# A change to a kernel

A Trainium2 kernel in raw Bass for eight cores. Each change is traced through the code before it is run; then its result is given, and at the end why.

## The inputs

From the reference program:

~~~python
D_MODEL = 1024
BATCH = 8
SEQ = 2048
DEPTH = 2
DEC_BATCH = 128
DEC_SEQ = 8
PAST_LEN = 2048
PAGE_SIZE = 128
N_A = DEPTH // 2
N_B = DEPTH - N_A
MIX_WIDTH = D_MODEL
TOK_WIDTH = MIX_WIDTH // 2
MEM_WIDTH = MIX_WIDTH - TOK_WIDTH
POOL_WINDOWS = (2, 4, 8, 16)
N_POOL_GROUPS = len(POOL_WINDOWS)
POOL_GROUP = TOK_WIDTH // N_POOL_GROUPS
POOL_STATE = max(POOL_WINDOWS) - 1
FOX_HEAD_DIM = 64
FOX_HEADS = TOK_WIDTH // FOX_HEAD_DIM
MEM_HEADS = 4
MEM_HEAD_DIM = MEM_WIDTH // MEM_HEADS
N_MEM = 256
D_FF = -(-8 * D_MODEL // (3 * 256)) * 256
QBLOCK = 128
EPS = 1e-6
FGATE_BIAS = 3.0
def setup_inputs(seed: int = 0) -> dict:
    key = jax.random.key(seed)
    ks = iter(jax.random.split(key, 40))
    nrm = lambda shape, s=1.0: jax.random.normal(next(ks), shape, jnp.float32) * s
    gain = lambda shape: 1.0 + 0.1 * jax.random.normal(next(ks), shape, jnp.float32)
    n_pages = PAST_LEN // PAGE_SIZE
    n_phys = -(-5 * DEC_BATCH * n_pages // 4)
    page_table = jax.random.permutation(next(ks), n_phys)[:DEC_BATCH * n_pages]
    page_table = page_table.reshape(DEC_BATCH, n_pages).astype(jnp.int32)
    return {
        "x_prompt": nrm((BATCH, SEQ, D_MODEL)),
        "x_sample": nrm((DEC_BATCH, DEC_SEQ, D_MODEL)),
        "cache_mem_k": nrm((DEPTH, DEC_BATCH, N_MEM, MEM_HEADS, MEM_HEAD_DIM)),
        "cache_mem_v": nrm((DEPTH, DEC_BATCH, N_MEM, MEM_HEADS, MEM_HEAD_DIM)),
        "state_pool": nrm((N_A, DEC_BATCH, POOL_STATE, TOK_WIDTH)),
        "cache_k": nrm((n_phys, PAGE_SIZE, FOX_HEADS, FOX_HEAD_DIM)),
        "cache_v": nrm((n_phys, PAGE_SIZE, FOX_HEADS, FOX_HEAD_DIM)),
        "cache_logf": jax.nn.log_sigmoid(FGATE_BIAS + nrm((n_phys, PAGE_SIZE, FOX_HEADS))),
        "page_table": page_table,
        "mem_prompt": nrm((BATCH, N_MEM, D_MODEL)),
        "g_mix": gain((DEPTH, D_MODEL)),
        "w_in": nrm((DEPTH, D_MODEL, MIX_WIDTH), D_MODEL ** -0.5),
        "w_out": nrm((DEPTH, MIX_WIDTH, D_MODEL), MIX_WIDTH ** -0.5),
        "g_ffn": gain((DEPTH, D_MODEL)),
        "w_gu": nrm((DEPTH, D_MODEL, 2 * D_FF), D_MODEL ** -0.5),
        "w_down": nrm((DEPTH, D_FF, D_MODEL), D_FF ** -0.5),
        "g_mem": gain((DEPTH, D_MODEL)),
        "w_mem_kv": nrm((DEPTH, D_MODEL, 2 * MEM_WIDTH), D_MODEL ** -0.5),
        "g_mem_q": gain((DEPTH, MEM_HEAD_DIM)),
        "g_mem_k": gain((DEPTH, MEM_HEAD_DIM)),
        "w_pool": nrm((N_A, N_POOL_GROUPS, POOL_GROUP, POOL_GROUP), POOL_GROUP ** -0.5),
        "pool_scale": gain((N_A, TOK_WIDTH)),
        "g_kv": gain((D_MODEL,)),
        "w_kv": nrm((D_MODEL, 2 * TOK_WIDTH), D_MODEL ** -0.5),
        "g_fox_k": gain((FOX_HEAD_DIM,)),
        "w_fg": nrm((D_MODEL, FOX_HEADS), D_MODEL ** -0.5),
        "b_fg": FGATE_BIAS + nrm((FOX_HEADS,), 0.1),
        "g_fox_q": gain((N_B, FOX_HEAD_DIM)),
    }
~~~

## The kernel

This version passes the check below. Parts that the changes do not touch are left out, as marked.

~~~python
import numpy as np
from collections import Counter
import concourse.bass as bass
import concourse.mybir as mybir
from concourse.bass_utils import run_bass_kernel_spmd
F32 = mybir.dt.float32
BF16 = mybir.dt.bfloat16
I32 = mybir.dt.int32
AF = mybir.ActivationFunctionType
ALU = mybir.AluOpType
AX = mybir.AxisListType
D = 1024
# ... lines 13 to 22 left out
NMEM = 256
EPS = 1e-6
TILES = [(0, 512), (512, 512), (1024, 512), (1536, 512), (2048, 128)]
NT = len(TILES)
ORDER = (4, 0, 1, 2, 3)
GROUPS = [(0, 4), (4, 4), (8, 4), (12, 4), (16, 4), (20, 2)]
RSQ128 = 1.0 / float(np.sqrt(128.0))
V_GMIX, V_GFFN, V_GMEM, V_GKV, V_GMQ, V_PSC, V_GFQ, V_GFK, V_BFG, NV, V_GMK, NVALL = 0, 16, 32, 48, 56, 58, 62, 64, 128, 136, 136, 392
# ... lines 31 to 33 left out
class Banks:
    def __init__(self, nc):
        self.t = [nc.alloc_psum_tensor("bank%d" % i, [128, 512], F32) for i in range(8)]
        self.full = [nc.alloc_semaphore("full%d" % i) for i in range(8)]
        self.free = [nc.alloc_semaphore("free%d" % i) for i in range(8)]
        self.nf = [0] * 8
# ... lines 40 to 42 left out
    def take(self, key, ring=(0, 1, 2, 3, 4, 5, 6), fills=1):
        b = ring[self.turn[ring] % len(ring)]
        self.turn[ring] += 1
        u = Use()
        u.t, u.full, u.free, u.nf, u.n = self.t[b], self.full[b], self.free[b], self.nf[b], self.n[b]
        self.nf[b] += fills
        self.n[b] += 1
        assert key not in self.use
        self.use[key] = u
        return u
# ... lines 53 to 57 left out
    def alloc(self, name, shape, dt):
        nbytes = int(np.prod(shape[1:])) * mybir.dt.size(dt)
        assert self.p + nbytes <= self.hi, (name, self.p, nbytes, self.hi)
        t = self.nc.alloc_sbuf_tensor_at(name, list(shape), dt, offset=self.p)
        self.p = (self.p + nbytes + 31) // 32 * 32
        return t
def build_program(nphys=NPHYS):
# ... lines 65 to 102 left out
    ps = Banks(nc)
# ... lines 104 to 113 left out
    hT = [fx.alloc("hT%d" % i, [128, 8, n], F32) for i, (_, n) in enumerate(TILES)]
# ... lines 115 to 118 left out
    ones_b = cb[:, 128:256]
# ... lines 120 to 125 left out
    ar = region(MK1, 4096)
    mkT = [None, ar.alloc("mkT1", [128, 4, NMEM], BF16)]
    mvb = [None, ar.alloc("mvb1", [128, 2, 512], BF16)]
    ar = region(KV0, 33024)
# ... lines 130 to 135 left out
    m_w = region(WIN1, 16384).alloc("m_w", [128, 8, D], BF16)
    p_wout = region(WIN1, 16384).alloc("p_wout", [128, 8, D], BF16)
    ar = region(STG, 45056)
# ... lines 139 to 148 left out
    mkT[0] = ar.alloc("mkT0", [128, 4, NMEM], BF16)
    mvb[0] = ar.alloc("mvb0", [128, 2, 512], BF16)
# ... lines 151 to 154 left out
    ar = Arena(nc, R + STG + 51200, RTOP)
# ... lines 156 to 168 left out
    ar = Arena(nc, early, RTOP)
# ... lines 170 to 175 left out
    ar = region(STG + 45056, 6144)
    sq = [ar.alloc("sq%d" % i, [128, 512], BF16) for i in range(2)]
    rs = [ar.alloc("rs%d" % i, [128, 512], F32) for i in range(2)]
    ar = region(KV0, 33024)
    wgu = [ar.alloc("wgu%d" % i, [128, 8, 2, 256], BF16) for i in range(3)]
    wdn = [None, ar.alloc("wdn1", [128, 4, D], BF16)]
    wdn[0] = region(STG, 8192).alloc("wdn0", [128, 4, D], BF16)
    xn = [None] * NT
    ar = region(STG + 16384, 28672)
    for i in (0, 1, 2, 4):
        xn[i] = ar.alloc("xn%d" % i, [128, 8, TILES[i][1]], BF16)
    ar = Arena(nc, R + STG + 51200, RTOP)
# ... lines 188 to 190 left out
    ar = region(STG + 16384, 24576)
    ystg = [ar.alloc("ystg%d" % i, [128, 1024], F32) for i in range(4)]
    ar = region(KV0, 33024)
    KTp = [ar.alloc("KTp%d" % i, [128, 4, 512], BF16) for i in range(4)]
    Vp = [ar.alloc("Vp%d" % i, [128, 4, 8, 65], BF16) for i in range(4)]
    ar = region(WIN1, 16384)
    f_win = ar.alloc("f_win", [128, 8, D], BF16)
    ar = region(WIN1, 16384)
    f_wout = ar.alloc("f_wout", [128, 8, D], BF16)
    ar = region(STG, 45056)
    wkv = ar.alloc("wkv", [128, 8, D], BF16)
    Xb1 = ar.alloc("Xb1", [128, 8, 512], BF16)
    k_sq = ar.alloc("k_sq", [128, 512], F32)
    k_kb = ar.alloc("k_kb", [128, 512], BF16)
    k_sv = [ar.alloc("k_sv%d" % i, [128, 512], F32) for i in range(2)]
    k_sk = [ar.alloc("k_sk%d" % i, [128, 512], F32) for i in range(2)]
    k_sm = [ar.alloc("k_sm%d" % i, [128, 24], F32) for i in range(2)]
# ... lines 208 to 214 stand in the diff
    qz = [region(MK1, 4096).alloc("qz0", [128, 4, 512], BF16), ar.alloc("qz1", [128, 4, 512], BF16)]
    biasJ = [ar.alloc("biasJ%d" % i, [128, 16, 8], F32) for i in range(2)]
    f_sm = [ar.alloc("f_sm%d" % i, [128, 4], F32) for i in range(2)]
    assert SMP >= STG + 51200
    ar = Arena(nc, R + SMP, RTOP)
    Kg = [ar.alloc("Kg%d" % j, [128, 2, 512], BF16) for j in range(4)]
    Vg = [ar.alloc("Vg%d" % j, [128, 2, 512], BF16) for j in range(4)]
    KTg = ar.alloc("KTg", [128, 4, 2, 128], BF16)
    Qs = ar.alloc("Qs", [128, 8, NSAMP], BF16)
    Q.append(Qs)
# ... lines 225 to 247 left out
    d_ko, d_vo = [sem("d_ko%d" % i) for i in range(2)], [sem("d_vo%d" % i) for i in range(2)]
# ... lines 249 to 258 left out
    s_rsM, s_rsX, s_rsD = sem("s_rsM"), sem("s_rsX"), sem("s_rsD")
    s_rs = sem("s_rs")
# ... lines 261 to 266 left out
    s_xn = sem("s_xn")
# ... lines 268 to 293 left out
    XL = [(xs[:, :], hT[4], 0)] + [(memp[mc * 128:(mc + 1) * 128, :], mT, mc) for mc in range(2)] + [(spool, None, 0)]
    XQ = {4: [0]}
    for i in range(4):
        XQ[i] = list(range(len(XL), len(XL) + 4))
        XL += [(xp[TILES[i][0] + tcn * 128:TILES[i][0] + (tcn + 1) * 128, :], hT[i], tcn) for tcn in range(4)]
# ... lines 299 to 304 left out
    def vcol(c):
        return vecs[:, c:c + 1]
    def bfv(t):
        return t[:, :].bitcast(BF16)
    NORMS = [("mix0", i) for i in ORDER] + [("ffn0", i) for i in range(NT)] + [("kv", 4), ("kv", 0)]
    NORMS += [("kv", i) for i in (1, 2, 3)] + [("mix1", i) for i in range(4)] + [("ffn1", i) for i in range(NT)]
    NIDX = {k: q for q, k in enumerate(NORMS)}
    GCOL = {"mix0": V_GMIX, "mix1": V_GMIX + 8, "ffn0": V_GFFN, "ffn1": V_GFFN + 8, "kv": V_GKV}
    CO = (4, 5, 6, 7, 0, 1, 2, 3)
    FFN_AFTER = {(0, 0): [("pl", 3, 3)], (0, 1): [("pl", 3, 3)], (0, 2): [("op", 0, 4, 7)], (0, 3): [("op", 0, 4, 7)], (0, 4): [("op", 0, 4, 7)],
                 (1, 0): [("op", 1, 2, 7)], (1, 1): [("op", 1, 3, 7)], (1, 2): [("op", 1, 3, 7)], (1, 3): [("op", 1, 4, 7)], (1, 4): [("op", 1, 3, 7)]}
    RSU, RSQ, XB = [], {}, {}
    def rs_use(key, kind, arg):
        RSQ[key] = len(RSU)
        RSU.append((kind, arg))
    XN = len([k for k in NORMS if k[0] == "mix0"]) * 8
    for k in NORMS[NT:]:
        XB[k] = XN
        XN += 16 if k == ("kv", 4) else 8
    for i in ORDER:
        for c in range(4, 8):
            rs_use(("h", 0, i, c), "b", ("ip", 0, i, c))
    for i in range(NT):
        rs_use(("ffn0", i), "x", XB[("ffn0", i)] + 8)
    for k in (("kv", 4), ("kv", 0)):
        rs_use(k, "x", XB[k] + (16 if k[1] == 4 else 8))
    for c in CO:
        rs_use(("h", 1, 4, c), "b", ("ip", 1, 4, c))
    for i in (1, 2, 3):
# ... lines 334 to 345 stand in the diff
    for ti, i in enumerate(ORDER):
        n += 4
        for g in range(4):
            n += 3 if i == 0 else 1
            ZE[("y", i, g)] = n
            ZP[(i, g)] = 6 * ti + (1, 3, 6, 6)[g]
        n += 4 if i >= 3 else 1
        ZE[("edge", i)] = n
# ... lines 354 to 380 left out
    for J in range(4):
        for hh in range(8):
            FQ[(J, hh)] = n
            n += 4 * J + 4
            BLK += [(J, hh, kc) for kc in range(4 * J + 4)]
    NBLK = len(BLK)
    def last_hT(stage, i):
        if stage == "ffn0":
            return ps[("op", 0, i, 7)]
        if stage in ("kv", "mix1"):
# ... lines 391 to 394 left out
    def tensor_program(e):
        cnt = Counter()
        Z0, N0, G0, KT0, SN0 = (0, 1), (3,), (2, 4, 7), (5,), (6,)
        def load_chunk(q):
            e.wait_ge(d_stg[q % 3], 16 * STGN[q])
            for half in range(2):
                u = ps.take(("x", q, half), G0)
# ... lines 402 to 407 left out
        def load_spool():
            e.wait_ge(d_spool, 32)
            for hb in range(2):
                u = ps.take(("sp", hb), G0)
# ... lines 412 to 416 left out
        def norm_sum(key, n, kk, ring=(4,)):
            u = ps.take(("nrm",) + key, ring, fills=0) if kk == 0 else ps[("nrm",) + key]
            if kk == 0 and u.n:
                e.wait_ge(u.free, u.n)
            k = cnt["sq"]
            cnt["sq"] += 1
            NS[key] = k + 1
            e.wait_ge(s_sq, k + 1)
            e.matmul(u.t[:, 0:n], lhsT=ones_b, rhs=sq[k % 2][:, 0:n], start=(kk == 0), stop=(kk == 7)).then_inc(s_nmm, 1)
        def head_sum(stage, i, n, c, ring=(3,)):
            u = ps.take(("nrm", stage, i, c), ring, fills=0)
            if u.n:
                e.wait_ge(u.free, u.n)
            k = cnt["sq"]
            cnt["sq"] += 1
            NS[(stage, i, c)] = k + 1
            e.wait_ge(s_sq, k + 1)
            e.matmul(u.t[:, 0:n], lhsT=bd_b if c < 4 else ones_b, rhs=sq[k % 2][:, 0:n], start=True, stop=True).then_inc(s_nmm, 1)
# ... lines 435 to 454 left out
        def project(key, n, wt, X, ring):
            u = ps.take(key, ring)
            if u.n:
                e.wait_ge(u.free, u.n)
            c = key[-1]
            for kk in range(8):
                mm = e.matmul(u.t[:, 0:n], lhsT=wt[:, kk, c * 128:(c + 1) * 128], rhs=X[:, kk, 0:n], start=(kk == 0), stop=(kk == 7))
            mm.then_inc(u.full, 1)
# ... lines 463 to 469 left out
        def mem_scores(i, h):
            w = ps[("ip", 0, i, 4 + h)]
            e.wait_ge(w.free, w.n + 1)
            for mc in range(2):
# ... lines 474 to 476 left out
                e.matmul(u.t[:, :], lhsT=mkT[0][:, h, mc * 128:(mc + 1) * 128], rhs=p_qm[:, h, :], start=True, stop=True).then_inc(u.full, 1)
# ... lines 478 to 592 left out
        def tile(ti):
            i = ORDER[ti]
            n = TILES[i][1]
            e.wait_ge(s_xn, 8 * (ti + 1))
# ... lines 597 to 630 left out
        def ffn(l):
            blk = 0
            for gi, (j0, nj) in enumerate(GROUPS):
                for jb in range(nj // 2):
# ... lines 635 to 637 left out
                    for i in range(NT):
                        n = TILES[i][1]
                        if blk == 0:
                            e.wait_ge(s_xn, XB[("ffn%d" % l, i)] + 8)
# ... lines 642 to 667 left out
        def slot(k):
            if 0 <= k - 2 < NST:
                values(k - 2)
            if sc_used(k):
                u = ps.take("sc", SCB, fills=0) if SCP[k] == 1 else ps["sc"]
                if SCP[k] == 1:
                    e.wait_ge(u.free, u.n)
                else:
                    e.wait_ge(s_sc, SC[("begin", k)])
                if k - 1 < NST:
                    mm = scores(k - 1, u)
                if k >= 3 and LAST[k - 3]:
                    w = ps[("so", k - 3 - STEPS[k - 3][2])]
                    e.wait_ge(w.free, w.n + 1)
                    mm = e.transpose(bfv(u.t)[:, 512:640], On[NLAST[k - 3] % 2][:, :], ident_b)
                mm.then_inc(s_scp, 1)
            if k < NST:
                e.wait_ge(d_Kg[k % 4], 16 * (k // 4 + 1))
                u = ps.take(("kt", k), KTB)
                if u.n:
                    e.wait_ge(u.free, u.n)
                for c in range(4):
                    for r in range(2):
                        o = (c * 2 + r) * 128
                        mm = e.transpose(bfv(u.t)[:, o:o + 128], Kg[k % 4][:, r, c * 128:(c + 1) * 128], ident_b)
                mm.then_inc(u.full, 1)
# ... lines 694 to 713 left out
        def values(k):
# ... lines 715 to 730 left out
            if LAST[k]:
                if kind == "f":
# ... lines 733 to 736 left out
                    e.matmul(u.t[:, 128:129], lhsT=Pn[:, :, :].rearrange("p c q -> p (c q)"), rhs=ones_b[:, 0:1],
                             start=False, stop=True, skip_group_check=True).then_inc(s_son, 1)
        def kv_chunk(q, X, cs):
            for what in range(3):
                u = ps.take(("kv", q, what), (what,))
                if u.n:
                    e.wait_ge(u.free, u.n)
                for kk in range(8):
                    if what < 2:
                        mm = e.matmul(u.t[:, :], lhsT=X[:, kk, cs], rhs=wkv[:, kk, what * 512:(what + 1) * 512], start=(kk == 0), stop=(kk == 7))
# ... lines 747 to 749 left out
        def kv_transpose(q):
            u = ps.take(("kvt", q), (3,))
# ... lines 752 to 757 left out
        def keys_and_values():
            for kk in range(8):
                norm_sum(("kv", 4), NSAMP, kk)
            for kk in range(8):
                norm_sum(("kv", 0), 512, kk)
            e.wait_ge(d_win[1], 32)
            e.wait_ge(d_cb, 32)
            e.wait_ge(s_xn, XB[("kv", 4)] + 16)
            for m, c in enumerate(CO):
                project(("ip", 1, 4, c), NSAMP, f_win, Xb[1][:, :, 128:256], (0, 1, 2))
                if m:
                    head_sum("mix1", 4, NSAMP, CO[m - 1])
            head_sum("mix1", 4, NSAMP, CO[7])
            e.wait_ge(d_wkv, 32)
            e.wait_ge(d_wfg, 16)
            kv_chunk(0, Xb[1], slice(0, 128))
            kv_transpose(0)
            u = ps.take(("lfc", 4), (2,))
# ... lines 776 to 780 left out
            for i in range(4):
                X = Xb[i % 2]
                nxt = ("kv", i + 1) if i < 3 else ("mix1", 0)
                e.wait_ge(s_xn, XB[("kv", i)] + 8)
                for tcn in range(4):
# ... lines 786 to 789 left out
                    if tcn < 2:
                        for kk in range(4 * tcn, 4 * tcn + 4):
                            norm_sum(nxt, 512, kk)
                    slot(2 * gc)
                    slot(2 * gc + 1)
            kv_transpose(16)
        def log_forgets():
            u = ps.take(("lfc", 0), (3,))
            if u.n:
                e.wait_ge(u.free, u.n)
            e.wait_ge(s_lfd, 2)
            for dd in range(16):
                mm = e.matmul(u.t[:, dd * 8:128], lhsT=cst[:, C_UT:C_UT + 128] if dd == 0 else ones_f,
                              rhs=lf_all[:, 0:16 - dd, :].rearrange("p g h -> p (g h)"), start=(dd == 0), stop=(dd == 15), skip_group_check=True)
            mm.then_inc(u.full, 1)
        def log_forget_ends():
            w = ps[("lfc", 0)]
            u = ps.take(("lfe", 0), (3,))
            if u.n:
# ... lines 809 to 855 stand in the diff
            c = hd // 2
            nq0 = max(0, kc - 4 * J) * 128
            u = ps.take(("fs", x), SR)
            if u.n:
                e.wait_ge(u.free, u.n)
            if kc == 0:
                e.wait_ge(s_qz, 2 + J * 8 + hd + 1)
            e.matmul(u.t[:, nq0:512], lhsT=KTp[kc // 4][:, c, (kc % 4) * 128:(kc % 4 + 1) * 128], rhs=qz[hd % 2][:, c, nq0:512],
                     start=True, stop=True).then_inc(u.full, 1)
        def fox_values(x):
            J, hd, kc = BLK[x]
            nq0 = max(0, kc - 4 * J)
            acc = ps.take(("fa", J, hd), AR, fills=0) if kc == 0 else ps[("fa", J, hd)]
# ... lines 869 to 878 left out
        def fox_transpose(J, half):
            u = ps.take(("ot", J, half), SR)
# ... lines 881 to 889 left out
        def fox_out(J, c):
            if c == 0:
                e.wait_ge(d_wout[1], 32)
                for w in (ps[("ot", J, 0)], ps[("ot", J, 1)], ps[("mN", 1, J, 3)]):
                    e.wait_ge(w.free, w.n + 1)
            project(("op", 1, J, c), 512, f_wout, Q[J], SR)
        def attention():
            fox_scores(0)
            fox_scores(1)
            for x in range(NBLK):
# ... lines 900 to 903 left out
                if x % 4 == 1:
                    slot(64 + x // 4)
# ... lines 906 to 912 left out
            for c in range(8):
                if c < 3:
                    slot(144 + c)
                fox_out(3, c)
                norm_sum(("ffn1", 0), 512, c)
            w = ps["sc"]
            e.wait_ge(w.free, w.n + 1)
            for c in range(8):
                project(("op", 1, 4, c), NSAMP, f_wout, Qs, SR)
                norm_sum(("ffn1", 1), 512, c)
        def write_y():
            q = 0
            for i, (c0, n) in enumerate(TILES):
                w = last_hT("y", i)
                e.wait_ge(w.free, w.n + 1)
                for tcn in range(n // 128):
                    for half in range(2):
                        u = ps.take(("y", q, half))
# ... lines 931 to 943 left out
    def scalar_program(e):
        cnt = Counter()
        def square(src, n):
            k = cnt["sq"]
            cnt["sq"] += 1
            if k >= 2:
                e.wait_ge(s_nmm, k - 1)
            e.activation(out=sq[k % 2][:, 0:n], in_=src, func=AF.Square).then_inc(s_sq, 1)
        def rstd(key, n, dim, buf, done):
            u = ps[("nrm",) + key]
            e.wait_ge(s_nmm, NS[key])
            e.activation(out=buf[:, 0:n], in_=u.t[:, 0:n], func=AF.Ln, scale=1.0 / dim, bias=EPS).then_inc(u.free, 1)
            e.wait_ge(u.free, u.n + 1)
            e.activation(out=buf[:, 0:n], in_=buf[:, 0:n], func=AF.Exp, scale=-0.5).then_inc(done, 1)
        def rs_turn(key):
            r = RSQ[key]
            if r >= 2:
                kind, arg = RSU[r - 2]
                if kind == "x":
                    e.wait_ge(s_xn, arg)
                else:
                    w = ps[arg]
                    e.wait_ge(w.free, w.n + 1)
            return rs[r % 2]
        def norm_rs(stage, i):
            rstd((stage, i), TILES[i][1], float(D), rs_turn((stage, i)), s_rs)
# ... lines 970 to 1001 left out
        def mem_rs(l, mc):
            m = l * 2 + mc
            e.wait_ge(s_mk, 5 * m + 2)
            e.activation(out=m_sm[:, 4:8], in_=m_sm[:, 0:4], func=AF.Ln, scale=1.0 / 128, bias=EPS).then_inc(s_mka, 1)
            e.wait_ge(s_mka, 3 * m + 1)
            e.activation(out=m_sm[:, 8:12], in_=m_sm[:, 4:8], func=AF.Exp, scale=-0.5).then_inc(s_mka, 1)
# ... lines 1008 to 1014 left out
        def mem_probs(i, h):
# ... lines 1016 to 1020 left out
            for mc in range(2):
                u = ps[("ms", 0, i, h, mc)]
                e.wait_ge(u.full, u.nf + 1)
                e.activation(out=p_Pm[h % 2][:, mc, :], in_=u.t[:, :], func=AF.Exp, scale=RSQ128).then_inc(u.free, 1)
        def mem_den(i, h):
# ... lines 1026 to 1032 left out
            e.activation(out=rsD[:, :], in_=u.t[:, :], func=AF.Ln).then_inc(u.free, 1)
            e.wait_ge(u.free, u.n + 1)
            e.activation(out=rsD[:, :], in_=rsD[:, :], func=AF.Exp, scale=-1.0).then_inc(s_rsD, 1)
        def pool_scale(i, g):
# ... lines 1037 to 1045 left out
            e.activation(out=(cat if i < 4 else cat4)[:, g, 0:n], in_=u.t[:, 0:n], func=AF.Identity, scale=vcol(V_PSC + g)).then_inc(u.free, 1)
        def slot0(s):
            b = s - 1
            if 0 <= b < BPC:
# ... lines 1050 to 1052 left out
                e.activation(out=p_Pms[b % 2][:, :], in_=ps[("s0",)].t[:, 0:64], func=AF.Exp, scale=RSQ128).then_inc(s_p0, 1)
            b = s - 2
            if 0 <= b < BPC:
# ... lines 1056 to 1059 left out
                e.activation(out=buf[:, 0:32], in_=ps[("s0",)].t[:, 96:128], func=AF.Ln).then_inc(s_r0, 1)
                e.wait_ge(s_r0, 2 * b + 1)
                e.activation(out=buf[:, 32:64], in_=buf[:, 0:32], func=AF.Exp, scale=-1.0).then_inc(s_r0, 1)
# ... lines 1063 to 1104 left out
        def tile(ti):
# ... lines 1106 to 1110 left out
            for m in range(8):
                if m < 4 and ti >= 2:
                    mem_probs(ORDER[ti - 1], m)
                if m == 4 and ti < 4:
                    e.wait_ge(s_xn, 8 * (ti + 1))
# ... lines 1116 to 1184 left out
        def slot(k):
            k -= 1
            if not 0 <= k < NST:
                return
            kind, b, j = STEPS[k]
            if k >= 2:
                e.wait_ge(s_pvs, k - 1)
            e.wait_ge(s_set, NSET)
            e.wait_ge(s_sc, SC[("t", k)])
            P = Pg[k % 2]
            if kind == "m":
                e.activation(out=P[:, :, :, 0:8].rearrange("p r c q -> p (r c) q"), in_=tmpS[:, :].rearrange("p (x q) -> p x q", q=16)[:, :, 0:8], func=AF.Exp).then_inc(s_pg, 1)
            else:
                e.activation(out=P[:, :, :, 0:16].rearrange("p r c q -> p (r c) q"), in_=tmpS[:, :].rearrange("p (x q) -> p x q", q=16), func=AF.Exp).then_inc(s_pg, 1)
                if j == 3:
                    e.wait_ge(s_sc, SC[("n", b)])
                    if b:
                        e.wait_ge(s_son, b)
                    e.activation(out=Pn[:, :, 0:16], in_=tmpN[:, :].rearrange("p (c q) -> p c q", c=4), func=AF.Exp).then_inc(s_pn, 1)
# ... lines 1204 to 1209 left out
        def kv_values(q):
            u = ps[("kv", q, 1)]
            if q >= 2:
                e.wait_ge(s_kd, 3 * (q - 2) + 2)
                e.wait_ge(d_vo[q % 2], 16 * (q // 2))
            e.wait_ge(u.full, u.nf + 1)
            e.copy(out=k_sv[q % 2][:, :], in_=u.t[:, :]).then_inc(u.free, 1)
        def kv_rs(q):
# ... lines 1218 to 1221 left out
            e.activation(out=sm[:, 8:16], in_=sm[:, 0:8], func=AF.Ln, scale=1.0 / 64, bias=EPS).then_inc(s_ka, 1)
            e.wait_ge(s_ka, 4 * q + 2)
            e.activation(out=sm[:, 16:24], in_=sm[:, 8:16], func=AF.Exp, scale=-0.5).then_inc(s_ka, 1)
# ... lines 1225 to 1230 left out
        def soft_plus(lo, hi):
            e.activation(out=lf_all[:, lo:hi, :], in_=lraw[:, lo:hi, :], func=AF.Exp, scale=-1.0).then_inc(s_lfa, 1)
            cnt["lf"] += 1
            e.wait_ge(s_lfa, cnt["lf"])
            e.activation(out=lraw[:, lo:hi, :], in_=lf_all[:, lo:hi, :], func=AF.Ln, bias=1.0).then_inc(s_lfa, 1)
            cnt["lf"] += 1
        def keys_and_values():
# ... lines 1238 to 1241 left out
            for m, c in enumerate(CO):
                head_square(1, 4, NSAMP, c)
                if m:
                    head_rs(1, 4, NSAMP, CO[m - 1])
            head_rs(1, 4, NSAMP, CO[7])
# ... lines 1247 to 1253 left out
            for i in range(4):
# ... lines 1255 to 1258 left out
                for tcn in range(4):
# ... lines 1260 to 1263 left out
                    if tcn < 2:
                        for kk in range(4 * tcn, 4 * tcn + 4):
                            square(hT[j % 4][:, kk, :], 512)
                    if tcn == 1:
                        norm_rs("kv" if j < 4 else "mix1", j % 4)
                    slot(2 * gc)
                    kv_cast(gc + 1)
                    slot(2 * gc + 1)
            w = ps[("kv", 16, 2)]
            e.wait_ge(w.free, w.n + 1)
            soft_plus(0, 16)
# ... lines 1275 to 1282 stand in the diff
                    if i == 0 and m == 1:
                        u = ps[("lfc", 0)]
                        e.wait_ge(u.full, u.nf + 1)
                        e.copy(out=fcum[:, :, :].rearrange("p g h -> p (g h)"), in_=u.t[:, 0:128]).then_inc(u.free, 1)
                    if i == 0 and m == 3:
# ... lines 1288 to 1321 stand in the diff
                nq0 = max(0, kc - 4 * J) * 128
                if hd == 0 and kc == 0:
                    e.wait_ge(s_bias, J + 1)
                if x == 0:
                    w = ps[("mN", 1, 3, 3)]
                    e.wait_ge(w.full, w.nf + 1)
                u = ps[("fs", x)]
                if x >= 4:
                    e.wait_ge(s_pv, x - 3)
                e.wait_ge(u.full, u.nf + 1)
                e.activation(out=PT[x % 4][:, nq0:512], in_=u.t[:, nq0:512], func=AF.Exp, scale=0.125,
                             bias=biasJ[J % 2][:, kc, hd:hd + 1]).then_inc(u.free, 1)
                if x % 4 == 1:
                    slot(64 + x // 4)
            for w in (ps[("fs", NBLK - 1)], ps[("fa", 3, 7)], last_hT("ffn1", 0)):
                e.wait_ge(w.free, w.n + 1)
            for c in range(8):
                if c < 3:
                    slot(144 + c)
                square(hT[0][:, c, :], 512)
            norm_rs("ffn1", 0)
# ... lines 1343 to 1362 left out
    def vector_program(e):
# ... lines 1364 to 1375 left out
        def mem_norm(l):
# ... lines 1377 to 1379 left out
            for kk in range(8):
                e.scalar_tensor_tensor(out=mn[:, kk, :], in0=mT[:, kk, :], scalar=vcol(V_GMEM + l * 8 + kk), in1=rsM[:, :],
                                       op0=ALU.mult, op1=ALU.mult).then_inc(s_mn, 1)
        def mem_sums(l, mc):
# ... lines 1384 to 1389 left out
            e.tensor_tensor(out=m_sk[:, :], in0=m_ktok[:, :], in1=m_ktok[:, :], op=ALU.mult).then_inc(s_mk, 1)
# ... lines 1391 to 1394 left out
            e.tensor_copy(out=mvb[l][:, mc, :], in_=m_sv[:, :]).then_inc(s_mk, 1)
        def mem_keys(l, mc):
# ... lines 1397 to 1399 left out
            e.tensor_tensor(out=h4(m_sk[:, :]), in0=h4(m_ktok[:, :]), in1=m_sm[:, 8:12].unsqueeze(2).to_broadcast([128, 4, 128]),
                            op=ALU.mult).then_inc(s_mk, 1)
            e.wait_ge(s_mk, 5 * m + 4)
            e.tensor_tensor(out=h4(m_sk[:, :]), in0=h4(m_sk[:, :]), in1=gmk[:, l * 128:(l + 1) * 128].unsqueeze(1).to_broadcast([128, 4, 128]),
                            op=ALU.mult).then_inc(s_mk, 1)
        def mem_turned(l, mc):
            u = ps[("mkt", l, mc)]
            e.wait_ge(u.full, u.nf + 1)
            e.tensor_copy(out=mkT[l][:, :, mc * 128:(mc + 1) * 128], in_=h4(bfv(u.t)[:, 0:512])).then_inc(u.free, 1)
        def norm_chunk(ti, kk):
            i = ORDER[ti]
            n = TILES[i][1]
            if kk == 0:
                e.wait_ge(s_rsX, ti + 1)
# ... lines 1414 to 1416 left out
            e.scalar_tensor_tensor(out=p_X[ti % 2][:, kk, 0:n], in0=hT[i][:, kk, :], scalar=vcol(V_GMIX + kk), in1=rsX[:, 0:n],
                                   op0=ALU.mult, op1=ALU.mult).then_inc(s_xn, 1)
        def query(i, c):
# ... lines 1420 to 1428 left out
            e.wait_ge(s_rs, r + 1)
            e.scalar_tensor_tensor(out=(p_qm[:, c - 4, 0:n] if i < 4 else cat4[:, c, :]), in0=u.t[:, 0:n], scalar=vcol(V_GMQ), in1=rs[r % 2][:, 0:n],
                                   op0=ALU.mult, op1=ALU.mult).then_inc(u.free, 1)
        def mem_mult(i, h):
# ... lines 1433 to 1441 left out
            e.tensor_tensor(out=cat[:, 4 + h, :], in0=u.t[:, :], in1=rsD[:, :], op=ALU.mult).then_inc(u.free, 1)
        def slot0(s):
# ... lines 1444 to 1452 left out
            if 0 <= b < BPC:
                e.wait_ge(s_r0, 2 * b + 2)
                e.tensor_tensor(out=cat4[:, 4:8, b * 8:(b + 1) * 8], in0=ps[("s0",)].t[:, 64:96].rearrange("p (c t) -> p c t", c=4),
                                in1=smem[b % 2][:, 32:64].rearrange("p (c t) -> p c t", c=4), op=ALU.mult).then_inc(s_o0 if b < BPC - 1 else ps[("s0",)].free, 1)
        def add_out0(i, c):
# ... lines 1458 to 1460 left out
            e.tensor_tensor(out=hT[i][:, c, :], in0=u.t[:, 0:n], in1=hT[i][:, c, :], op=ALU.add).then_inc(u.free, 1)
        def ffn_norm(l, i, kk):
            if kk == 0:
                r = RSQ[("ffn%d" % l, i)]
                e.wait_ge(s_rs, r + 1)
# ... lines 1466 to 1471 left out
            e.scalar_tensor_tensor(out=xn[i][:, kk, :], in0=hT[i][:, kk, :], scalar=vcol(V_GFFN + 8 * l + kk), in1=rs[r % 2][:, 0:TILES[i][1]],
                                   op0=ALU.mult, op1=ALU.mult).then_inc(s_xn, 1)
# ... lines 1474 to 1498 left out
        def pooled(ti, g):
# ... lines 1500 to 1502 left out
            scale = 1.0 / (2 << g)
# ... lines 1504 to 1629 left out
        def ffn(l):
            blk = 0
            for gi, (j0, nj) in enumerate(GROUPS):
                for jb in range(nj // 2):
                    for i in range(NT):
# ... lines 1635 to 1638 left out
                        for jj in range(2):
# ... lines 1640 to 1642 left out
                            e.tensor_tensor(out=aT[i][:, 2 * jb + jj, :], in0=u.t[:, 0:n], in1=sg[(blk * 2 * NT + 2 * i + jj) % 2][:, 0:n], op=ALU.mult).then_inc(u.free, 1)
# ... lines 1644 to 1649 left out
                for i in range(NT):
# ... lines 1651 to 1653 left out
                    for c in range(8):
                        u = ps[("dn", l, gi, i, c)]
                        e.wait_ge(u.full, u.nf + 1)
                        e.tensor_tensor(out=hT[i][:, c, :], in0=u.t[:, 0:n], in1=hT[i][:, c, :], op=ALU.add).then_inc(u.free, 1)
# ... lines 1658 to 1666 left out
        def slot(k):
            if k + 1 < NST and STEPS[k + 1][0] == "f" and STEPS[k + 1][2] == 0:
                prefix(STEPS[k + 1][1])
            if sc_used(k):
                sc_read(k)
            if k < NST:
                u = ps[("kt", k)]
                if k:
                    e.wait_ge(s_scp, SCP[k])
                e.wait_ge(u.full, u.nf + 1)
                e.tensor_copy(out=KTg[:, :, :, :].rearrange("p c r s -> p (c r s)"), in_=bfv(u.t)[:, :]).then_inc(u.free, 1)
            if k >= 2 and k - 2 < NST and LAST[k - 2]:
                finish(k - 2)
        def sc_read(k):
            s, o, bank = k - 1, k - 3, ps["sc"].t
            e.wait_ge(s_scp, SCP[k])
            if s < NST:
# ... lines 1684 to 1686 left out
                if kind == "m":
                    e.tensor_scalar(out=tmpS[:, :].rearrange("p (x q) -> p x q", q=16)[:, :, 0:8], in0=bank[:, 0:128].rearrange("p (x q) -> p x q", q=16)[:, :, 0:8],
                                    scalar1=RSQ128, scalar2=None, op0=ALU.mult).then_inc(s_sc, 1)
                else:
                    if j == 0:
                        e.wait_ge(s_sc, SC[("b", b)])
                    e.scalar_tensor_tensor(out=tmpS[:, :].rearrange("p (x t) -> p x t", t=8), in0=bank[:, 0:128].rearrange("p (x t) -> p x t", t=8), scalar=0.125,
                                           in1=biasb[b % 2][:, 2 * j:2 * j + 2, :].rearrange("p r h -> p (r h)").unsqueeze(2).to_broadcast([128, 16, 8]),
                                           op0=ALU.mult, op1=ALU.add).then_inc(s_sc, 1)
                if kind == "f" and j == 3:
# ... lines 1697 to 1700 left out
                    e.scalar_tensor_tensor(out=tmpN[:, :].rearrange("p (x t) -> p x t", t=8), in0=bank[:, 128:192].rearrange("p (x t) -> p x t", t=8), scalar=0.125,
                                           in1=nfnew[:, :].unsqueeze(2).to_broadcast([128, 8, 8]), op0=ALU.mult, op1=ALU.add).then_inc(s_sc, 1)
                if kind == "f" and j == 4:
                    e.wait_ge(s_pn, b + 1)
                    e.tensor_tensor(out=Pn[:, :, 0:16].rearrange("p c (x t) -> p c x t", t=8), in0=Pn[:, :, 0:16].rearrange("p c (x t) -> p c x t", t=8),
                                    in1=masks_b[:, b * 8:(b + 1) * 8].unsqueeze(1).unsqueeze(1).to_broadcast([128, 4, 2, 8]), op=ALU.mult).then_inc(s_pm, 1)
# ... lines 1707 to 1725 left out
        def finish(k):
# ... lines 1727 to 1739 left out
            e.tensor_scalar(out=On[n % 2][:, :], in0=u.t[:, 0:128], scalar1=rden[n % 2][:, 0:1], scalar2=None, op0=ALU.mult).then_inc(u.free, 1)
        def query_head(i, n, c):
            r = RSQ[("h", 1, i, c)]
            u = ps[("ip", 1, i, c)]
            e.wait_ge(s_rs, r + 1)
            e.scalar_tensor_tensor(out=Q[i][:, c, 0:n], in0=u.t[:, 0:n], scalar=vcol(V_GFQ if c < 4 else V_GMQ + 1), in1=rs[r % 2][:, 0:n],
                                   op0=ALU.mult, op1=ALU.mult).then_inc(u.free, 1)
        def normal(key, gains, i, kk, dst):
            n = TILES[i][1]
            r = RSQ[key]
            e.wait_ge(s_rs, r + 1)
            e.scalar_tensor_tensor(out=dst, in0=hT[i][:, kk, :], scalar=vcol(gains + kk), in1=rs[r % 2][:, 0:n], op0=ALU.mult, op1=ALU.mult).then_inc(s_xn, 1)
# ... lines 1752 to 1766 left out
        def kv_keys(q):
            u = ps[("kv", q, 0)]
            if q >= 2:
                e.wait_ge(d_ko[q % 2], 16 * (q // 2))
            e.wait_ge(s_ka, 4 * q + 3)
            e.tensor_tensor(out=h3(k_sk[q % 2][:, :]), in0=h3(u.t[:, :]), in1=k_sm[q % 2][:, 16:24].unsqueeze(2).to_broadcast([128, 8, 64]),
                            op=ALU.mult).then_inc(u.free, 1)
            e.wait_ge(u.free, u.n + 1)
            e.tensor_tensor(out=h3(k_sk[q % 2][:, :]), in0=h3(k_sk[q % 2][:, :]), in1=vecs[:, V_GFK:V_GFK + 64].unsqueeze(1).to_broadcast([128, 8, 64]),
                            op=ALU.mult).then_inc(s_kd, 1)
# ... lines 1777 to 1781 left out
        def keys_and_values():
            w = ps[("dn", 0, 5, 4, 7)]
            e.wait_ge(w.full, w.nf + 1)
            for i in range(NT):
                w = last_hT("kv", i)
                e.wait_ge(w.free, w.n + 1)
            for kk in range(8):
                normal(("kv", 4), V_GKV, 4, kk, Xb[1][:, kk, 0:128])
            for kk in range(8):
                normal(("kv", 4), V_GMIX + 8, 4, kk, Xb[1][:, kk, 128:256])
# ... lines 1792 to 1799 left out
            for kk in range(8):
                normal(("kv", 0), V_GKV, 0, kk, Xb[0][:, kk, :])
            for c in CO:
                query_head(4, NSAMP, c)
            e.wait_ge(s_set, NSET)
            w = ps[("ip", 1, 4, 3)]
            e.wait_ge(w.free, w.n + 1)
            for c in range(4):
                for hh in range(2):
                    hp = slice(hh * 64, hh * 64 + 64)
                    e.tensor_copy(out=qbd[hp, c, :, hh * 8:(hh + 1) * 8], in_=Qs[hp, c, :].rearrange("p (b t) -> p b t", b=BPC)).then_inc(s_set, 1)
# ... lines 1811 to 1816 left out
            e.tensor_scalar(out=lf_all[:, 16, :], in0=lraw[:, 16, :], scalar1=-1.0, scalar2=None, op0=ALU.mult).then_inc(s_lfd, 1)
            u = ps[("lfc", 4)]
            e.wait_ge(u.full, u.nf + 1)
            e.tensor_scalar(out=nfnew[:, :], in0=u.t[:, 0:8], scalar1=-1.0, scalar2=None, op0=ALU.mult).then_inc(u.free, 1)
            for i in range(4):
                j = i + 1
                for tcn in range(4):
# ... lines 1824 to 1830 left out
                    slot(2 * gc)
# ... lines 1832 to 1834 left out
                    if tcn >= 2:
                        for kk in range(4 * tcn - 8, 4 * tcn - 4):
                            if j < 4:
                                normal(("kv", j), V_GKV, j, kk, Xb[j % 2][:, kk, :])
                            else:
                                normal(("mix1", 0), V_GMIX + 8, 0, kk, Xb[0][:, kk, :])
                    slot(2 * gc + 1)
            kv_turned(16)
            e.wait_ge(s_lfa, 4)
            e.tensor_scalar(out=lf_all[:, 0:16, :], in0=lraw[:, 0:16, :], scalar1=-1.0, scalar2=None, op0=ALU.mult).then_inc(s_lfd, 1)
        def queries():
            for i in range(4):
                if i == 2:
                    for p in range(2):
                        e.wait_ge(d_ko[p], 16 * (9 - p))
                        e.wait_ge(d_vo[p], 16 * (9 - p))
                for m, c in enumerate(CO):
# ... lines 1852 to 1868 stand in the diff
            e.wait_ge(s_rs, r + 1)
            e.wait_ge(u.full, u.nf + 1)
            e.tensor_tensor(out=Q[i][:, 4 + hd, :], in0=u.t[:, :], in1=rs[r % 2][:, :], op=ALU.mult).then_inc(u.free, 1)
        def fox_bias(J):
            if J == 0:
                w = ps[("lfe", 0)]
                e.wait_ge(w.free, w.n + 1)
            elif J >= 2:
                w = ps[("fs", FQ[(J - 1, 0)] - 1)]
# ... lines 1878 to 1881 left out
        def fox_mask(x):
# ... lines 1883 to 1886 left out
            e.tensor_tensor(out=PT[x % 4][:, nq0:nq0 + 128], in0=PT[x % 4][:, nq0:nq0 + 128], in1=ut_b, op=ALU.mult).then_inc(s_msk, 1)
        def fox_normal(J, hd):
# ... lines 1889 to 1900 left out
            e.tensor_tensor(out=otok[:, :, hd, :], in0=accv[:, :, 0:64], in1=f_sm[q % 2][:, 0:4].unsqueeze(2).to_broadcast([128, 4, 64]),
                            op=ALU.mult).then_inc(acc.free, 1)
        def fox_turned(J, half):
            u = ps[("ot", J, half)]
            e.wait_ge(u.full, u.nf + 1)
            e.tensor_copy(out=Q[J][:, 0:4, half * 256:half * 256 + 256].rearrange("p c (q t) -> p q c t", q=2),
                          in_=bfv(u.t)[:, :].rearrange("p (q c t) -> p q c t", q=2, c=4)).then_inc(u.free, 1)
        def add_out(i, n, c):
            u = ps[("op", 1, i, c)]
            e.wait_ge(u.full, u.nf + 1)
            e.tensor_tensor(out=hT[i][:, c, :], in0=u.t[:, 0:n], in1=hT[i][:, c, :], op=ALU.add).then_inc(u.free, 1)
        def fox_pad(J, c):
            w = ps[("ip", 1, J, c)]
# ... lines 1914 to 1917 left out
            for hh in range(2):
                hp = slice(hh * 64, hh * 64 + 64)
                e.tensor_copy(out=qz[hh][hp, c, :], in_=Q[J][hp, c, :]).then_inc(s_qz, 1)
        def attention():
            w = ps[("mN", 1, 3, 3)]
            e.wait_ge(w.full, w.nf + 1)
            for hh in range(2):
                e.memset(qz[hh][64 - hh * 64:128 - hh * 64, :, :], 0.0).then_inc(s_qz, 1)
# ... lines 1926 to 1979 left out
    def gpsimd_program(e):
# ... lines 1981 to 1983 left out
        def page_indices():
            e.wait_ge(d_ptb, 16)
            e.wait_ge(d_cint, 16)
            e.tensor_scalar(out=itmp[:, :], in0=ptb[:, :], scalar1=8, scalar2=None, op0=ALU.mult).then_inc(s_idx, 1)
            e.tensor_scalar(out=rg8[:, :], in0=cint[:, :], scalar1=8, scalar2=None, op0=ALU.mult).then_inc(s_idx, 1)
            e.tensor_scalar(out=itmp2[:, :], in0=ptb[:, :], scalar1=64, scalar2=None, op0=ALU.mult).then_inc(s_idx, 1)
# ... lines 1990 to 2065 left out
        def load_ffn(l):
# ... lines 2067 to 2073 left out
            for gi, (j0, nj) in enumerate(GROUPS):
                for jb in range(nj // 2):
# ... lines 2076 to 2081 left out
                    for what in range(2):
                        e.dma_start(out=ws[:, :, what, :], in_=w_gu[l][:, what * DFF + j * 128:what * DFF + j * 128 + 256].rearrange("(k p) n -> p k n", p=128)).then_inc(d_wgu[q % 3], 16)
# ... lines 2084 to 2137 left out
    def sync_program(e):
# ... lines 2139 to 2164 left out
        for mc in range(2):
# ... lines 2166 to 2172 left out
        for mc in range(2):
# ... lines 2174 to 2180 left out
        for q in range(17):
# ... lines 2182 to 2184 left out
            e.dma_start(out=(vrp if q else vrs)[r0:r0 + 128, :], in_=k_sv[q % 2][:, :]).then_inc(d_vo[q % 2], 16)
            e.wait_ge(s_kd, 3 * q + 3)
            e.dma_start(out=(krp if q else krs)[r0:r0 + 128, :], in_=k_sk[q % 2][:, :]).then_inc(d_ko[q % 2], 16)
# ... lines 2188 to 2204 left out
        for i in range(2):
            e.wait_ge(d_ko[i], 16 * (9 - i))
            e.wait_ge(d_vo[i], 16 * (9 - i))
# ... lines 2208 to 2308 left out
~~~

## The check

Each version is built for the chip and then run in the instruction-level simulator with its race detector on. The run must end, and the outputs must be finite and agree with the reference within bounds. A version can fail by a data race, a semaphore race, a deadlock, NaN or inf, wrong values, a read of memory that it has not written, or a refusal by the build. The simulator fills memory that was never written with NaN and refuses most reads of bytes that still belong to an earlier tile.

## Change 1, to the kernel above

~~~diff
--- before.py
+++ after.py
@@ -208,7 +208,8 @@
     Xb = [region(STG + 36864, 8192).alloc("Xb0", [128, 8, 512], BF16), Xb1]
     ar = region(STG, 36864)
     Q = [ar.alloc("Q%d" % i, [128, 8, 512], BF16) for i in range(4)]
-    Pm = [ar.alloc("Pm%d" % i, [128, 2, 512], BF16) for i in range(2)]
+    Pm = ar.alloc("Pm", [128, 2, 512], BF16)
+    rsQ = ar.alloc("rsQ", [128, 512], F32)
     ar = region(STG + 32768, 51200 - 32768)
     PT = [ar.alloc("PT%d" % i, [128, 512], BF16) for i in range(4)]
     otok = ar.alloc("otok", [128, 4, 8, 64], BF16)
@@ -334,12 +335,11 @@
         rs_use(("kv", i), "x", XB[("kv", i)] + 8)
     rs_use(("mix1", 0), "x", XB[("mix1", 0)] + 8)
     for i in range(4):
-        for c in CO:
-            rs_use(("h", 1, i, c), "b", ("ip", 1, i, c))
-        if i < 3:
-            rs_use(("mix1", i + 1), "x", XB[("mix1", i + 1)] + 8)
-        for hh in range(4):
-            rs_use(("d", i, hh), "b", ("mN", 1, i, hh))
+        for m in range(9):
+            if m:
+                rs_use(("h", 1, i, CO[m - 1]), "b", ("ip", 1, i, CO[m - 1]))
+            if 4 <= m < 8:
+                rs_use(("d", i, m - 4), "b", ("mN", 1, i, m - 4))
     for i in range(NT):
         rs_use(("ffn1", i), "x", XB[("ffn1", i)] + 8)
     ZE, ZP, n = {}, {}, 2
@@ -809,47 +809,60 @@
                 e.wait_ge(u.free, u.n)
             e.wait_ge(w.free, w.n + 1)
             e.matmul(u.t[:, 0:32].rearrange("p (j h) -> p j h", j=4), lhsT=cst[:, C_E127:C_E127 + 128], rhs=fcum[:, 3::4, :], start=True, stop=True).then_inc(u.full, 1)
+        RM = (2, 3)
         def queries():
             for i in range(4):
-                e.wait_ge(s_xn, XB[("mix1", i)] + 8)
+                if i == 0:
+                    e.wait_ge(s_xn, XB[("mix1", 0)] + 8)
                 for m, c in enumerate(CO):
-                    project(("ip", 1, i, c), 512, f_win, Xb[0], (0, 1, 2))
+                    if 1 <= m <= 4 and i < 3:
+                        for kk in (2 * m - 2, 2 * m - 1):
+                            norm_sum(("mix1", i + 1), 512, kk)
+                    if m == 0:
+                        slot(32 + 8 * i)
+                    query_project(i, m, c)
                     if m:
-                        head_sum("mix1", i, 512, CO[m - 1])
-                    if i < 3:
-                        norm_sum(("mix1", i + 1), 512, m)
+                        head_sum("mix1", i, 512, CO[m - 1], RM)
                     if i == 0 and m == 1:
                         log_forgets()
                     if i == 0 and m == 3:
                         log_forget_ends()
-                    slot(32 + 8 * i + m)
-                head_sum("mix1", i, 512, CO[7])
-                memory(i)
-        def memory(i):
-            RM = (0, 1, 2, 3)
-            def keys(hd):
-                w = ps[("ip", 1, i, 4 + hd)]
+                    if m >= 4:
+                        mem_scores1(i, m - 4)
+                    if m:
+                        slot(32 + 8 * i + m)
+                    if m >= 4:
+                        mem_values1(i, m - 4)
+                head_sum("mix1", i, 512, CO[7], RM)
+        def query_project(i, m, c):
+            u = ps.take(("ip", 1, i, c), (0, 1))
+            if u.n:
+                e.wait_ge(u.free, u.n)
+            for kk in range(8):
+                if m == 0 and i:
+                    e.wait_ge(s_xn, XB[("mix1", i)] + kk + 1)
+                mm = e.matmul(u.t[:, :], lhsT=f_win[:, kk, c * 128:(c + 1) * 128], rhs=Xb[0][:, kk, :], start=(kk == 0), stop=(kk == 7))
+            mm.then_inc(u.full, 1)
+        def mem_scores1(i, hd):
+            w = ps[("ip", 1, i, 4 + hd)]
+            e.wait_ge(w.free, w.n + 1)
+            for mc in range(2):
+                u = ps.take(("ms", 1, i, hd, mc), RM)
+                if u.n:
+                    e.wait_ge(u.free, u.n)
+                e.matmul(u.t[:, :], lhsT=mkT[1][:, hd, mc * 128:(mc + 1) * 128], rhs=Q[i][:, 4 + hd, :], start=True, stop=True).then_inc(u.full, 1)
+        def mem_values1(i, hd):
+            for mc in range(2):
+                w = ps[("ms", 1, i, hd, mc)]
                 e.wait_ge(w.free, w.n + 1)
+            for what in range(2):
+                u = ps.take(("mD" if what == 0 else "mN", 1, i, hd), RM)
+                if u.n:
+                    e.wait_ge(u.free, u.n)
                 for mc in range(2):
-                    u = ps.take(("ms", 1, i, hd, mc), RM)
-                    if u.n:
-                        e.wait_ge(u.free, u.n)
-                    e.matmul(u.t[:, :], lhsT=mkT[1][:, hd, mc * 128:(mc + 1) * 128], rhs=Q[i][:, 4 + hd, :], start=True, stop=True).then_inc(u.full, 1)
-            keys(0)
-            for hd in range(4):
-                if hd < 3:
-                    keys(hd + 1)
-                for mc in range(2):
-                    w = ps[("ms", 1, i, hd, mc)]
-                    e.wait_ge(w.free, w.n + 1)
-                for what in range(2):
-                    u = ps.take(("mD" if what == 0 else "mN", 1, i, hd), RM)
-                    if u.n:
-                        e.wait_ge(u.free, u.n)
-                    for mc in range(2):
-                        mm = e.matmul(u.t[:, :], lhsT=ones_b if what == 0 else mvb[1][:, mc, hd * 128:(hd + 1) * 128],
-                                      rhs=Pm[hd % 2][:, mc, :], start=(mc == 0), stop=(mc == 1))
-                    mm.then_inc(u.full, 1)
+                    mm = e.matmul(u.t[:, :], lhsT=ones_b if what == 0 else mvb[1][:, mc, hd * 128:(hd + 1) * 128],
+                                  rhs=Pm[:, mc, :], start=(mc == 0), stop=(mc == 1))
+                mm.then_inc(u.full, 1)
         SR, AR = (0, 1, 2), (3, 4)
         def fox_scores(x):
             J, hd, kc = BLK[x]
@@ -1275,8 +1288,9 @@
         def queries():
             for i in range(4):
                 for m, c in enumerate(CO):
-                    if i < 3:
-                        square(hT[i + 1][:, m, :], 512)
+                    if m < 4 and i < 3:
+                        for kk in (2 * m, 2 * m + 1):
+                            square(hT[i + 1][:, kk, :], 512)
                     head_square(1, i, 512, c)
                     if m:
                         head_rs(1, i, 512, CO[m - 1])
@@ -1288,34 +1302,35 @@
                         u = ps[("lfe", 0)]
                         e.wait_ge(u.full, u.nf + 1)
                         e.copy(out=fend[:, :, :].rearrange("p g h -> p (g h)"), in_=u.t[:, 0:32]).then_inc(u.free, 1)
+                    if i == 0 and m == 4:
+                        for p in range(2):
+                            e.wait_ge(d_ko[p], 16 * (9 - p))
+                            e.wait_ge(d_vo[p], 16 * (9 - p))
+                    if m >= 4:
+                        mem_probs1(i, m - 4)
                     slot(32 + 8 * i + m)
+                    if m >= 4:
+                        mem_den1(i, m - 4)
+                    if m == 4 and i < 3:
+                        if i:
+                            e.wait_ge(s_xn, XB[("mix1", i)] + 8)
+                        rstd(("mix1", i + 1), 512, float(D), rsQ, s_rsX)
                 head_rs(1, i, 512, CO[7])
-                if i < 3:
-                    norm_rs("mix1", i + 1)
-                memory(i)
-        def memory(i):
-            def probs(hd):
-                if i or hd >= 2:
-                    w = ps[("mN", 1, i if hd >= 2 else i - 1, (hd - 2) % 4)]
-                    e.wait_ge(w.full, w.nf + 1)
-                for mc in range(2):
-                    u = ps[("ms", 1, i, hd, mc)]
-                    e.wait_ge(u.full, u.nf + 1)
-                    e.activation(out=Pm[hd % 2][:, mc, :], in_=u.t[:, :], func=AF.Exp, scale=RSQ128).then_inc(u.free, 1)
-            if i == 0:
-                for p in range(2):
-                    e.wait_ge(d_ko[p], 16 * (9 - p))
-                    e.wait_ge(d_vo[p], 16 * (9 - p))
-            probs(0)
-            for hd in range(4):
-                if hd < 3:
-                    probs(hd + 1)
-                r = rs_turn(("d", i, hd))
-                u = ps[("mD", 1, i, hd)]
+        def mem_probs1(i, hd):
+            if i or hd:
+                w = ps[("mN", 1, i if hd else i - 1, (hd - 1) % 4)]
+                e.wait_ge(w.full, w.nf + 1)
+            for mc in range(2):
+                u = ps[("ms", 1, i, hd, mc)]
                 e.wait_ge(u.full, u.nf + 1)
-                e.activation(out=r[:, :], in_=u.t[:, :], func=AF.Ln).then_inc(u.free, 1)
-                e.wait_ge(u.free, u.n + 1)
-                e.activation(out=r[:, :], in_=r[:, :], func=AF.Exp, scale=-1.0).then_inc(s_rs, 1)
+                e.activation(out=Pm[:, mc, :], in_=u.t[:, :], func=AF.Exp, scale=RSQ128).then_inc(u.free, 1)
+        def mem_den1(i, hd):
+            r = rs_turn(("d", i, hd))
+            u = ps[("mD", 1, i, hd)]
+            e.wait_ge(u.full, u.nf + 1)
+            e.activation(out=r[:, :], in_=u.t[:, :], func=AF.Ln).then_inc(u.free, 1)
+            e.wait_ge(u.free, u.n + 1)
+            e.activation(out=r[:, :], in_=r[:, :], func=AF.Exp, scale=-1.0).then_inc(s_rs, 1)
         def attention():
             for x in range(NBLK):
                 J, hd, kc = BLK[x]
@@ -1852,17 +1867,17 @@
                     if m:
                         query_head(i, 512, CO[m - 1])
                     slot(32 + 8 * i + m)
-                query_head(i, 512, CO[7])
+                    if m >= 5:
+                        memory(i, m - 5)
                 w = ps[("ip", 1, i, 3)]
                 e.wait_ge(w.full, w.nf + 1)
-                for part in range(2):
-                    if i < 3:
-                        for kk in range(4 * part, 4 * part + 4):
-                            normal(("mix1", i + 1), V_GMIX + 8, i + 1, kk, Xb[0][:, kk, :])
-                    if part == 0:
-                        memory(i, 0)
-                for hd in range(1, 4):
-                    memory(i, hd)
+                if i < 3:
+                    e.wait_ge(s_rsX, NT + i + 1)
+                    for kk in range(8):
+                        e.scalar_tensor_tensor(out=Xb[0][:, kk, :], in0=hT[i + 1][:, kk, :], scalar=vcol(V_GMIX + 8 + kk), in1=rsQ[:, :],
+                                               op0=ALU.mult, op1=ALU.mult).then_inc(s_xn, 1)
+                query_head(i, 512, CO[7])
+                memory(i, 3)
         def memory(i, hd):
             r = RSQ[("d", i, hd)]
             u = ps[("mN", 1, i, hd)]
~~~

### Trace

1. The diff, hunk by hunk:
 - SBUF: `Pm` becomes one [128,2,512] BF16 tile (2048 B) and `rsQ` [128,512] F32 (2048 B) takes the place of the second.
 - RSU: drops `("mix1", i+1)` for i<3 and interleaves `("h",…)` with `("d",…)`.
 - Tensor `queries`: projections move to banks (0,1). Head sums, `ms`, `mD` and `mN` move to RM = (2,3). Memory attention is spread over m = 4..7, and slot(32+8i) comes before the first projection.
 - Scalar `queries`: two squares per m for m<4; `mem_probs1` before the slot and `mem_den1` after it; `rstd` into `rsQ` signalling `s_rsX`.
 - Vector `queries`: `memory(i, m-5)` after the slot for m>=5; next-tile normalisation from `rsQ`; `query_head(CO[7])` and `memory(i, 3)` last.

2. Space. Four Q tiles take 32768 B, `Pm` ends at 34816 and `rsQ` at 36864, exactly the region's size. What lay there? `wkv` 16384, `Xb1` to 24576, `k_sq` to 26624, `k_kb` to 27648, `k_sv` to 31744, `k_sk` to 35840, then `k_sm`. Scalar waits `e.wait_ge(d_ko[p], 16 * (9 - p))` and the `d_vo` twin at i=0, m=4, before both `mem_probs1` and the `rstd`. The stores, and the vector work feeding them, are then done.

3. Does `rsQ` clash with its successors? `PT2` and `PT3` cover it. Its last reader is vector at i=2. Those eight writes raise `s_xn`, the tensor engine waits on `XB[("mix1", 3)] + kk + 1` and later raises `mN(1,3,3).full`, on which scalar waits at x==0. Rewriting `rsQ` at i=1 waits `XB[("mix1", 1)] + 8`. `s_rsX` had one increment per mix0 tile as far as printed, so `NT + i + 1` = 6, 7, 8 fits.

4. Does RSU order match scalar order? The list gives h0 h1 h2 h3 d0 h4 d1 h5 d2 h6 d3 h7. Scalar at m=4 does `head_rs(CO[3])`, then `mem_den1(0)`; at m=5 h4, then d1; h7 comes after the loop. They agree, and vector looks indices up through RSQ.

5. Square order. Scalar at m=0: A0, A1, h0; m=1: A2, A3, h1; through m=3: A6, A7, h3; then h4 to h7. Tensor at m=1: A0, A1, projection 1, h0; m=2: A2, A3, projection 2, h1; and so on. Same sequence.
 Can the two `sq` buffers lock? Scalar's h1 at m=1 waits for the A2 matmul, which the tensor engine issues at m=2 before projection 2. Projection 2 (bank 0) waits `query_head(CO[0])`, which needs `head_rs(CO[0])`, after h1 on scalar. A2 precedes the blocked projection, so this proceeds. The m=3 and m=4 trips have the same shape.

6. Ring RM, i=0, in take order (index mod 2 chooses the bank, assuming the turn starts at 0):
 - 0: nrm h0, bank 2. 1: h1, bank 3. 2: h2, bank 2. 3: h3, bank 3.
 - m=4: 4: ms(0,0), bank 2. 5: ms(0,1), bank 3. 6: mD(0), bank 2. 7: mN(0), bank 3.
 - m=5: 8: h4, bank 2. 9: ms(1,0), bank 3. 10: ms(1,1), bank 2.
 `lfc` and `lfe` also pass through bank 3, freed by scalar copies at m=1 and m=3. Each take waits `e.wait_ge(u.free, u.n)`, meaning all earlier uses of that bank are freed.

7. m=4 in full. ms(0,0) needs h2 freed, done at scalar m=3. ms(0,1) needs h3 freed: `head_rs(CO[3])` at scalar m=4, before `mem_probs1(0)`. Tensor slot(36) follows, then `mem_values1(0)` after both `ms` are freed; mD(0) and mN(0) fill. Scalar slot(36) then `mem_den1(0)` frees mD(0). This trip completes.

8. m=5. The tensor engine does projection 5 (bank 1, freed by `query_head(CO[3])` at vector m=4), head_sum h4 (bank 2, freed by `mem_den1(0)`), then `mem_scores1(0, 1)`. ms(1,0) takes bank 3, whose previous use is mN(0). Who frees mN(0)? Only vector `memory(0, 0)`: `e.tensor_tensor(out=Q[i][:, 4 + hd, :], in0=u.t[:, :], in1=rs[r % 2][:, :], op=ALU.mult).then_inc(u.free, 1)`.

9. Where is that on vector? The m=5 body is `query_head(i, 512, CO[4])`, then `slot(32 + 8 * i + m)` = slot(37), and only then `if m >= 5: memory(i, m - 5)`. Does vector slot(37) need anything the tensor engine has not yet issued? It contains `u = ps[("kt", k)]` and `e.wait_ge(u.full, u.nf + 1)` for k=37. That `full` is raised by the transposes in tensor slot(37). Tensor program order at m=5 is `mem_scores1(i, 1)`, then `slot(37)`, so slot(37) sits behind the ms(1,0) wait.
 The cycle: tensor waits bank 3 free from `memory(0,0)`; `memory(0,0)` sits behind vector slot(37); vector slot(37) waits on tensor slot(37); that sits behind the first wait.

10. Can anything break it? Is `k < NST` true at 37? Slots run to 143 through `slot(64 + x // 4)` with 320 blocks, and on to 146, with tensor values lagging by two, so NST is well above 37. Does the starting turn matter? Takes 7 and 9 differ by two, so they share a bank under either parity. Could another instruction free mN(0)? A use gets one free, and mN is read only in vector `memory`. The reordering window of the tensor engine does not help: the Trainium skill states that it pulls LDWEIGHTS ahead only, with matmuls in program order, and these waits sit in the engine's own instruction stream. Scalar cannot help either: it waits in `mem_probs1(0, 1)` for ms(1,0).full.

11. Remaining places. The `Xb0` rewrite waits `ip(1,i,3).full`, after the last projection reading it. The new vector operands (SBUF in0, a [128,1] scalar, SBUF in1, start partition 0) are legal. No earlier fault appears.

12. Forecast: the three engines stop in the first query tile at m=5, on every schedule, since the cycle is made of program order and counted waits. No race or wrong value precedes it in the printed lines.

Verdict before the run: it deadlocks (chance of passing: 3 in 100).

### Result

The version deadlocked.

~~~text
DeadlockException: Deadlock detected!
simulate(): machine quiescent with 5 timeline(s) still parked — deadlock:
  Core 0: PE waits for ACT, ACT waits for PE.
  Core 0: PE is stuck at I-7604 (EventSemaphore, just before kernel.py:853): free3 (Sem111) is 124 and must be >= 125. ACT I-19847 (Activation, kernel.py:1326) would add 1, but comes 1 instruction after I-19846, where ACT is stuck; 130 more instructions would add to it.
  Core 0: ACT is stuck at I-19846 (EventSemaphore, just before kernel.py:1326): full3 (Sem103) is 87 and must be >= 88. PE I-7605 (Matmult, kernel.py:853) would add 1, but comes 1 instruction after I-7604, where PE is stuck; 99 more instructions would add to it.
  Core 0: SP is stuck at I-28503 (EventSemaphore, just before kernel.py:2215): free3 (Sem111) is 124 and must be >= 251. ACT I-19847 (Activation, kernel.py:1326) would add 1, but comes 1 instruction after I-19846, where ACT is stuck; 130 more instructions would add to it.
  Core 0: PL is stuck at I-27656 (EventSemaphore, just before kernel.py:2146): s_pvs (Sem195) is 35 and must be >= 36. PE I-7619 (Matmult, kernel.py:728) would add 1, but comes 15 instructions after I-7604, where PE is stuck; 108 more instructions would add to it.
  Core 0: DVE is stuck at I-24535 (EventSemaphore, just before kernel.py:1708): s_scp (Sem200) is 36 and must be >= 37. PE I-7629 (Matmult, kernel.py:704) would add 1, but comes 25 instructions after I-7604, where PE is stuck; 108 more instructions would add to it.
~~~

## Trying a fix

Steps 8 and 9 found this: PE's free3 wait (124, needs 125) is ms(1,0)'s, ACT's full3 wait is for that score, and DVE's s_scp wait (36, needs 37) is slot(37). A repair must put vector `memory(i, m - 5)` before its slot, for m = 5, 6 and 7 alike.

~~~diff
--- before.py
+++ after.py
@@ -1867,7 +1867,7 @@
                     if m:
                         query_head(i, 512, CO[m - 1])
-                    slot(32 + 8 * i + m)
                     if m >= 5:
                         memory(i, m - 5)
+                    slot(32 + 8 * i + m)
                 w = ps[("ip", 1, i, 3)]
                 e.wait_ge(w.full, w.nf + 1)
~~~

At m = 5, 6 and 7, `memory` needs only the mN and the reciprocal issued at the end of the previous m, and `query_head` needs a head sum placed before the scores, so neither waits on the coming slot. Ring RM takes 24 turns per tile, so later tiles repeat the same banks. Counts and space are unchanged. The remaining risk is a wait in a left-out line or a fault that the deadlock hid; a pass is likely. Chance of passing: 87 in 100.

The patched version passed the check.

The run confirms that the vector reorder removes the deadlock, and that no fault hidden behind it fails the check; the patched version was not run on a chip. It is a cure: bank 3 is freed before the slot, while the interleaving and the two-bank ring stay. It gives up letting the vector slot run before the memory multiply. That the s_scp wait is slot(37)'s rests on the left-out `SCP` table, so it is likely; the message itself puts the count that DVE needs 25 instructions after PE's stop, behind the blocked take. The "must" of the try is too strong: the patch is one order that breaks the cycle, and the printed text does not show it to be the only one.

## Why change 1 failed

The rule, from the code: an in-order program cannot pass its own wait, so the instruction that frees a bank must not stand behind a wait that only work issued by the taking engine after its take can satisfy. Before the change, both the tensor and the vector `memory` calls of a tile came after all its slots, so no slot stood between the fill of an mN bank and its free. A chip would hang too, since the Trainium skill lists an unsatisfiable set of semaphore waits as a cause of hangs; not run.

The trace in hindsight. The forecast of the trace was right, and by the real cause; steps 8 and 9 decided it.

Step 9 picked the `kt` wait inside slot 37. The message shows DVE stopped at an s_scp wait, likely the one in `sc_read` of the same slot, which closes the same cycle. The message pairs PE with ACT because it names ACT's release of ms(1,0) as an instruction that would add to free3; that release can only follow the blocked fill, and the free that is missing is the one in vector `memory(0, 0)`.

The deadlock agrees with step 10's view that slot 37 is live, and that scalar waits for ms(1,0). Step 3's s_rsX count rested on left-out lines, and the stop said nothing of it; the patched version ran past those waits and passed. Steps 2 to 5 and 11 named no second fault, and none showed.

To carry over. When work is interleaved with per-step slots across engines and moved onto a smaller bank ring, find for each bank take the instruction that frees its previous use, and check that no wait ahead of that instruction needs something the taking engine issues after the take.
